# A change to a kernel

A Trainium2 kernel in raw Bass. Each change is traced through the code before it is run; then its result is given, and at the end why.

## The inputs

From the reference program:

~~~python
D_MODEL = 1024
BATCH = 1
SEQ = 256
DEPTH = 2
MIX_WIDTH = D_MODEL
LRU_WIDTH = MIX_WIDTH // 2
LRU_BLOCKS = 8
LRU_BLOCK_DIM = LRU_WIDTH // LRU_BLOCKS
CONV_WIDTH = 4
LRU_C = 8.0
N_HEADS = 8
HEAD_DIM = (MIX_WIDTH - LRU_WIDTH) // N_HEADS
N_KV = 2
Q_PER_KV = N_HEADS // N_KV
NSA_WIDTH = N_HEADS * HEAD_DIM
KV_WIDTH = N_KV * HEAD_DIM
N_BRANCHES = 3
CMP_BLOCK = 32
CMP_STRIDE = 16
SEL_BLOCK = 64
SEL_TOPN = 16
WINDOW = 512
Q_BLOCK = 128
FORCE_BONUS = 1e4
NEG = -1e30
PEER_HEADS = 8
PEER_KEYS = 128
PEER_TOPK = 16
PEER_KEY_DIM = 128
N_EXPERTS = PEER_KEYS * PEER_KEYS
PEER_CHUNK = 512
IN_SPLITS = (LRU_WIDTH, LRU_WIDTH, NSA_WIDTH, KV_WIDTH, KV_WIDTH, KV_WIDTH, KV_WIDTH, KV_WIDTH, KV_WIDTH, N_HEADS * N_BRANCHES)
IN_COLS = sum(IN_SPLITS)
ALPHA = (2 * DEPTH) ** 0.25
BETA = (8 * DEPTH) ** -0.25
LN_EPS = 1e-5
DEPTH_2 = 1
GRID_W = 64
CTX_LEN = 256
EPS = 1e-6
N_MOD = 6
MLA_V = 128
MLA_HEADS = D_MODEL // MLA_V
MLA_NOPE = 128
MLA_ROPE = 64
ROPE_BASE = 10000.0
def setup_inputs(seed=0):
    out = dict(first_inputs(seed))
    for name, value in second_inputs(seed + 1).items():
        if name != "x":
            out[name + "_2"] = value
    return out
def setup_inputs(seed=0):
    import zlib
    import numpy as np
    out = dict(_drawn_inputs(seed))
    spreads = {}
    factors = {'lru_ba': 8.0,
     'lru_bx': 7.646,
     'cmp_pos_k': 7.918,
     'cmpk_b1': 8.0,
     'cmpk_b2': 200.0,
     'cmpv_b1': 3.554,
     'gn_lru_g': 3.535,
     'gn_nsa_g': 3.478,
     'ctx_2': 3.578,
     'norm_mix_g_2': 8.0,
     'mla_q_norm_g_2': 8.0,
     'mla_kv_norm_g_2': 8.0,
     'hg_lb_logits_2': 4.856,
     'hg_norm_g_2': 6.984,
     'norm_ffn_g_2': 16.516,
     'b_router_2': 33.584,
     'b_gate_up_2': 64.0,
     'b_down_2': 200.0,
     'final_norm_g_2': 27.806}
    for name, (base, spread) in spreads.items():
        noise = np.random.default_rng([zlib.crc32(name.encode()), seed]).standard_normal(out[name].shape)
        drawn = base * np.exp(spread * noise) if base else spread * noise
        out[name] = jnp.asarray(drawn.astype(out[name].dtype))
    for name, factor in factors.items():
        out[name] = (out[name] * factor).astype(out[name].dtype)
    return out
~~~

## The kernel

This version passes the check below. Parts that the changes do not touch are left out, as marked.

~~~python
from contextlib import ExitStack
import numpy as np
import concourse.bass as bass
from concourse import mybir
F32 = mybir.dt.float32
BF16 = mybir.dt.bfloat16
F32R = mybir.dt.float32r
U32 = mybir.dt.uint32
I32 = mybir.dt.int32
ALU = mybir.AluOpType
ACT = mybir.ActivationFunctionType
AX = mybir.AxisListType
MUL, ADD, SUB, MAX, MIN, EQ = ALU.mult, ALU.add, ALU.subtract, ALU.max, ALU.min, ALU.is_equal
ALPHA = 4.0 ** 0.25
NSLOT = 3
PIECE = 4096
# ... lines 17 to 24 left out
EXTRA = 15
LEVELS = [64, 32, 16, 8, 4, 2, 1]
C_ID, C_ONE, C_IOTA, C_I16, C_PERM, C_VAL, C_E5, C_E6, C_CB, C_MF, C_MB, C_COS, C_SIN = (
    0, 128, 256, 384, 400, 528, 529, 530, 531, 771, 1027, 1283, 1539)
NC_COLS = 1795
(P_BIN, P_CW, P_CB, P_BA, P_BX, P_LAM, P_POSK, P_POSV, P_B1K, P_B2K, P_B1V, P_GL, P_GN, P_B2V, P_BTOK,
 P_W2K, P_W2V, P_SK, P_WA, P_WX) = (0, 16, 32, 36, 40, 44, 48, 80, 112, 113, 114, 115, 119, 123, 187,
                                    467, 595, 659, 915, 1427)
NP_COLS = 1939
# ... lines 34 to 46 left out
        self.sem, self.at, self.e, self.n, self.known = sem, at, None, 0, {}
    def begin(self, e):
        self.e, self.n, self.known = e, 0, {}
    def wait_ge(self, sem, n):
        if n > self.known.get(sem, 0):
            self.known[sem] = n
            if self.e is not None:
                self.e.wait_ge(sem, n)
    def settle(self, lag):
        self.wait_ge(self.sem, self.n - lag)
    def mark(self, *key):
        self.at.put(key if len(key) > 1 else key[0], self.sem, self.n)
class Tensor(Engine):
# ... lines 60 to 65 left out
    def mm(self, o, pairs):
        n = len(pairs)
        for i, (l, r) in enumerate(pairs):
            self.one(o, l, r, i == 0, i == n - 1, i == n - 1)
    def tr(self, o, src, ident):
        n = src.shape[0]
        if self.e is not None:
            self.e.transpose(o, src, ident[0:n, 0:n]).then_inc(self.sem, 1)
        self.n += 1
class Scalar(Engine):
    def act(self, o, i, f, bias=None, scale=1.0, acc=None):
        self.settle(0)
        kw = {}
        if bias is not None:
            kw["bias"] = bias
        if acc is not None:
            kw["accum_out"] = acc
        if self.e is not None:
            self.e.activation(o, i, f, scale=scale, **kw).then_inc(self.sem, 1)
        self.n += 1
class Vector(Engine):
    def tt(self, o, a, b, op, lag=0):
        self.settle(lag)
        if self.e is not None:
            self.e.tensor_tensor(o, a, b, op).then_inc(self.sem, 1)
        self.n += 1
    def ts(self, o, a, s1, s2, o1, o2, lag=0):
        self.settle(lag)
        if self.e is not None and o2 is None:
            self.e.tensor_scalar(o, a, s1, None, o1).then_inc(self.sem, 1)
        elif self.e is not None:
            self.e.tensor_scalar(o, a, s1, s2, o1, o2).then_inc(self.sem, 1)
        self.n += 1
    def stt(self, o, a, s, b, o1, o2, lag=0):
        self.settle(lag)
        if self.e is not None:
            self.e.scalar_tensor_tensor(out=o, in0=a, scalar=s, in1=b, op0=o1, op1=o2).then_inc(self.sem, 1)
        self.n += 1
# ... lines 104 to 113 left out
    def recip(self, o, i, lag=0):
        self.settle(lag)
        if self.e is not None:
            self.e.reciprocal(o, i).then_inc(self.sem, 1)
        self.n += 1
    def memset(self, o, v, lag=0):
        self.settle(lag)
        if self.e is not None:
            self.e.memset(o, v).then_inc(self.sem, 1)
        self.n += 1
    def scan(self, o, a, b, v, o1, o2, lag=0):
        self.settle(lag)
        if self.e is not None:
            self.e.tensor_tensor_scan(o, a, b, v, o1, o2).then_inc(self.sem, 1)
        self.n += 1
# ... lines 129 to 158 left out
class Sync(Engine):
    def dma(self, dst, src, sem):
        if self.e is not None:
            self.e.dma_start(dst, src).then_inc(sem, 16)
class Slots:
    def __init__(self, bufs, at):
        self.bufs, self.at, self.place = list(bufs), at, {}
        self.restart()
    def restart(self):
        self.n, self.tenant = 0, [None] * len(self.bufs)
    def take(self, *key):
        i = self.n % len(self.bufs)
        self.n += 1
        before, self.tenant[i], self.place[key] = self.tenant[i], key, i
        return self.bufs[i], self.at["back", before] if before else (None, 0)
    def of(self, *key):
        return self.bufs[self.place[key]] if key in self.place else self.bufs[0]
    def back(self, q, *key):
        self.at.put(("back", key), q.sem, q.n)
class Ring:
    def __init__(self, places, at):
        self.places, self.at, self.place = list(places), at, {}
        self.restart(len(places))
    def restart(self, first):
        self.tenant = [None] * (2 * len(self.places))
        self.in_turn(range(first))
    def in_turn(self, places):
        self.n, self.turns = 0, [2 * p + h for p in places for h in range(2)]
    def take(self, cols, *key):
        wide = cols > HALF
        if wide and self.n % 2:
            self.n += 1
        i = self.turns[self.n % len(self.turns)]
        self.n += 1 + wide
        before = [k for k in self.tenant[i:i + 1 + wide] if k]
        self.tenant[i:i + 1 + wide] = [key] * (1 + wide)
        self.place[key] = i
        return i, [self.at["back", k] for k in before]
    def half(self, i):
        return self.places[i // 2][:, i % 2 * HALF:]
    def of(self, *key):
        return self.half(self.place.get(key, 0))
# ... lines 201 to 203 left out
    def back(self, q, *key):
        self.at.put(("back", key), q.sem, q.n)
def bc(ap, axis, n):
    ap = ap.unsqueeze(axis)
    shape = list(ap.shape)
    shape[axis] = n
    return ap.broadcast_to(shape)
def build(nc, d, out):
    with ExitStack() as ctx:
# ... lines 213 to 216 left out
        at = Marks()
        P = Tensor(sem("pe_steps"), at)
        V = Vector(sem("dve_steps"), at)
        A = Scalar(sem("act_steps"), at)
        G = Vector(sem("pool_steps"), at)
        S = Sync(None, at)
        with nc.sbuf_tensor("ring", [128, NSLOT * PIECE], F32) as ring_t:
# ... lines 224 to 226 left out
        xT_t = sb("xT", 2048)
        cst = sb("cst", NC_COLS)
        pp = sb("pp", NP_COLS)
        mq = sb("mq", 64)
        mod_t = sb("mod", 96)
        sc_t = sb("sc", 256)
        mod = mod_t[:, :].rearrange("p (j v) -> p j v", v=2)
        sc = sc_t[:, :].rearrange("p (c r) -> p c r", r=32)
        ARENA = (212800 - 4 * (NSLOT * PIECE + 4096 + NC_COLS + NP_COLS + 416)) // 4 // 8 * 8
        with nc.sbuf_tensor("arena", [128, ARENA], F32) as arena:
# ... lines 237 to 241 left out
        x3 = xtok[:, :].rearrange("p (t n) -> p t n", t=2)
        xT = xT_t[:, :].rearrange("p (c t) -> p c t", c=8)
        top = [0]
        def ar(cols, dt=F32):
            a = top[0]
            top[0] += (cols + 7) // 8 * 8
            assert top[0] <= ARENA, (top[0], ARENA)
            return arena[:, a:a + cols]
        def ar3(a, b):
            return ar(a * b).rearrange("p (a b) -> p a b", a=a)
# ... lines 252 to 254 left out
        ones = cst[:, C_ONE:C_ONE + 128]
        iota = cst[:, C_IOTA:C_IOTA + 128]
        def par(c, n=1):
            return pp[:, c:c + n]
        ring = Ring([ring_t[:, i * PIECE:(i + 1) * PIECE] for i in range(NSLOT)], at)
        s_ring = [sem(f"ring{i}_landed") for i in range(2 * NSLOT)]
        fills = [0] * (2 * NSLOT)
        banks = Slots(bank, at)
        s_landed = {}
        s_out = sem("out_stored")
        def load(src, cols, *key):
            i, before = ring.take(cols, *key)
            load_at(i, before, src, cols, *key)
        def load_at(i, before, src, cols, *key):
            fills[i] += 1
            for s, n in before:
                S.wait_ge(s, n)
            S.dma(ring.half(i)[:, 0:cols], src, s_ring[i])
            at.put(("landed", key), s_ring[i], 16 * fills[i])
        def once(dst, src, *key):
            name = "_".join(str(k) for k in key)
            if name not in s_landed:
                s_landed[name] = sem(f"{name}_landed")
            S.dma(dst, src, s_landed[name])
            at.put(("landed", key), s_landed[name], 16)
# ... lines 280 to 292 left out
        def to_xT_act(tk, *key):
            for a in (0, 4):
                b = banks.of("xT", a, tk, *key)
                A.wait_ge(*at[("xT turned", a, tk, *key)])
# ... lines 297 to 307 left out
        def layer_norm_dve(form, z, ln, st, mv, dst, *key):
            for t in range(2):
# ... lines 310 to 315 left out
                V.wait_ge(*at["landed", ln])
# ... lines 317 to 324 left out
        xpad = ar3(4, 259)
        gT = ar3(4, 256)
        qT = ar3(4, 256)
        kT = ar3(4, 256)
        vtok = ar3(2, 256)
        gates = ar3(2, 24)
        alibi = ar3(8, 256)
        xc = ar3(4, 256)
        lr = ar3(4, 256)
# ... lines 334 to 345 stand in the diff
        sbuf = [ar3(8, 256) for _ in range(2)]
        pbuf = [ar4(2, 8, 128) for _ in range(2)]
        sts = [ar(32) for _ in range(2)]
# ... lines 349 to 388 stand in the diff
            P.wait_ge(s, n)
            P.wait_ge(*at["mod rows", j])
            P.tr(b[:, 0:128], mod_rows[j % 2], ident)
            P.mark("mod turned", j)
        def pe_mod(j):
# ... lines 394 to 397 left out
            P.wait_ge(*at["landed", ("w_mod", j)])
# ... lines 399 to 406 left out
        def dve_mod_turn(j):
            b = banks.of("modT", j)
            V.wait_ge(*at["mod turned", j])
            V.tt(mod[:, 4 * j:4 * j + 4, :], b[:, 0:128].rearrange("p (g r) -> p g r", g=4)[:, :, 0:2],
# ... lines 411 to 434 stand in the diff
            if br == 0:
                P.wait_ge(*at["kc", l])
            for g in range(2):
# ... lines 438 to 446 left out
        def pe_turns(l, i):
            tk, br = its[i]
            n_, nt = (15, 1) if br == 0 else (128, tk + 1)
            for kt in range(nt):
                for h0 in (0, 4):
                    b, (s, n) = banks.take("pT", l, i, kt, h0)
                    P.wait_ge(s, n)
                    P.wait_ge(*at["exp", l, i])
                    for h in range(h0, h0 + 4):
                        P.tr(b[0:n_, (h - h0) * 128:(h - h0) * 128 + 128],
                             sbuf[i % 2][:, h, kt * 128:kt * 128 + n_], ident)
# ... lines 458 to 464 stand in the diff
            P.wait_ge(*at["kz", l])
            w1 = ring.of("cmp_w1", l, n_)[:, 0:2048].rearrange("p (j e) -> p j e", j=32)
# ... lines 467 to 480 stand in the diff
            p_ = pbuf[i % 2]
            vo = (br - 1) * 128
# ... lines 483 to 486 left out
            if br == 0:
                P.wait_ge(*at["vc", l])
            for h in range(8):
                g = h // 4
                if br == 0:
                    pairs = [(p_[0:15, 0, h, :], vc[0:15, 64 * g:64 * g + 64])]
                else:
# ... lines 494 to 536 stand in the diff
                b, (s, n) = banks.take("tok", l, tk)
                P.wait_ge(s, n)
# ... lines 539 to 564 stand in the diff
                P.wait_ge(*at["osum", l])
# ... lines 566 to 572 stand in the diff
            lam = par(P_LAM, 4)
            V.wait_ge(*at["landed", ("pp", l)])
            V.ts(sp[:, 0:4], lam, -1.0, None, MUL, None)
            V.tt(sp[:, 4:8], lam, sp[:, 0:4], MIN)
            V.mark("lam", l)
            V.wait_ge(*at["lam exp", l])
# ... lines 579 to 586 left out
            V.tt(sp[:, 20:24], sp[:, 20:24], sp[:, 12:16], MUL)
            V.ts(sp[:, 0:4], sp[:, 0:4], 0.0, None, MAX, None)
            V.tt(sp[:, 20:24], sp[:, 20:24], sp[:, 0:4], ADD)
            V.ts(sp[:, 20:24], sp[:, 20:24], -8.0, None, MUL, None)
        def dve_scores(l, i):
# ... lines 592 to 598 stand in the diff
            if i >= 2:
                V.wait_ge(*at["s read", l, i - 2])
            for g in range(2):
                for j0 in range(0, 4, per):
# ... lines 603 to 605 left out
                    V.stt(s_[:, h0:h0 + per, 0:nk], b[:, 0:per * nk].rearrange("p (h k) -> p h k", h=per), 0.125,
                          bias[:, h0:h0 + per, :], MUL, ADD)
                    banks.back(V, "s", l, i, g, j0)
            V.red(st[:, 0:8], s_[:, :, 0:nk], MAX, neg=True)
            V.mark("max", l, i)
        def dve_values(l, i):
            tk, br = its[i]
# ... lines 613 to 619 stand in the diff
            b = banks.of("o", l, i)
            o3 = osum[:, tk, :].rearrange("p (h d) -> p h d", h=8)
            V.wait_ge(*at["o", l, i])
            V.tt(o3 if br == 1 else o_tmp, b[:, :].rearrange("p (h d) -> p h d", h=8), bc(st[:, 24:32], 2, 64), MUL)
            banks.back(V, "o", l, i)
            if br != 1:
                V.tt(o3, o3, o_tmp, ADD)
        def dve_add_out(l, k, col, tk, dh):
            zz = mz[:, tk, dh * 512:dh * 512 + 512]
# ... lines 629 to 691 stand in the diff
                        s = slice(64 * g, 64 * g + 64)
# ... lines 693 to 728 stand in the diff
                for c in range(4):
# ... lines 730 to 735 stand in the diff
            end_stage(V, "V", "mix", l)
        def act_exps(l, i):
            tk, br = its[i]
            s_, st = sbuf[i % 2], sts[i % 2]
            nk = 15 if br == 0 else 128 * (tk + 1)
            A.wait_ge(*at["max", l, i])
            for h in range(8):
                A.act(s_[:, h, 0:nk], s_[:, h, 0:nk], ACT.Exp, bias=st[:, h:h + 1], acc=st[:, 8 + h:9 + h])
            A.mark("exp", l, i)
        def act_turns(l, i):
            tk, br = its[i]
            n_, nt = (15, 1) if br == 0 else (128, tk + 1)
            if i >= 2:
                A.wait_ge(*at["o", l, i - 2])
            for kt in range(nt):
                for h0 in (0, 4):
                    A.wait_ge(*at["p turned", l, i, kt, h0])
                    A.act(pbuf[i % 2][0:n_, kt, h0:h0 + 4, :],
# ... lines 754 to 813 stand in the diff
                A.act(sqb, osum[:, tk, :], ACT.Square, acc=ss[:, 4 + tk:5 + tk])
            A.act(ss[:, 6:8], ss[:, 4:6], ACT.Sqrt, scale=1.0 / 512, bias=cst[:, C_E5:C_E5 + 1])
            A.mark("nsa rms", l)
            layer_norm_act(m_mv, "mix", l)
# ... lines 818 to 825 stand in the diff
        e16 = ar(512).bitcast(BF16).rearrange("p (c n d) -> p c n d", c=2, d=2)
        keys16 = ar(64).bitcast(BF16)
# ... lines 828 to 902 left out
        def pe_stage1(l, c):
            P.wait_ge(*at["landed", ("u", l, c // 2)])
            if c >= 2:
                P.wait_ge(*at["gelu", l, c - 2])
# ... lines 907 to 917 left out
        def pe_build(l, n):
# ... lines 919 to 921 left out
            P.wait_ge(*at["gates hot", l, n])
# ... lines 923 to 940 left out
        def pe_peer(l):
            after_stage(P, "mix", l)
            route_banks.restart()
            for j in range(4):
                P.wait_ge(*at["landed", ("wq", l, j)])
# ... lines 946 to 1040 left out
        def dve_gate(l, n):
            q, t0 = n // 16, n % 16 * 16
            V.wait_ge(*at["gelu", l, 32 * q + 31])
# ... lines 1044 to 1070 left out
        def dve_add_sum(l, tk, dh):
            ds_ = slice(dh * 512, dh * 512 + 512)
            V.wait_ge(*at["summed", l, tk, dh])
            V.stt(pz[:, tk, ds_], x3[:, tk, ds_], ALPHA, acc[2 * tk + dh][:, :], MUL, ADD)
        def dve_peer(l):
# ... lines 1076 to 1084 left out
            V.wait_ge(*at["gate exp", l])
# ... lines 1086 to 1128 left out
        def act_stage1(l, c):
            A.wait_ge(*at["up", l, c])
            if c >= ROUTED:
                A.wait_ge(*at["gates split", l])
# ... lines 1133 to 1136 left out
        def act_split_u(l, c):
            if c not in turn:
                return
            A.wait_ge(*at["landed", ("u", l, c // 2)])
# ... lines 1141 to 1150 left out
        def act_split_v(l, c):
            A.wait_ge(*at["landed", ("vt", l, c // 2)])
# ... lines 1153 to 1156 left out
        def act_peer(l):
# ... lines 1158 to 1160 left out
            for j in range(4):
                for hf in range(2):
                    A.wait_ge(*at["q", l, j, hf])
# ... lines 1164 to 1180 left out
            A.wait_ge(*at["gate logits", l])
# ... lines 1182 to 1291 left out
        def pe_task(kind, k, ct):
            P.wait_ge(*at["landed", ("w_hg", kind, k)])
# ... lines 1294 to 1305 left out
        def act_task(kind, k, ct):
# ... lines 1307 to 1316 left out
            else:
                if kind == "q" and k:
                    A.wait_ge(*at["unit weighed", 1])
                if kind in ("ga", "gb") and k:
                    A.wait_ge(*at["half", 0])
# ... lines 1322 to 1324 left out
        def sp_mixer():
# ... lines 1326 to 1340 left out
            for name in "PVAG":
                S.wait_ge(*at["attended", name])
# ... lines 1343 to 1357 left out
        def pe_project(n_ct, n_, ndc, rhs, *key):
            P.wait_ge(*at[("landed", key)])
# ... lines 1360 to 1399 left out
        def pe_mixer():
            banks.restart()
            after_stage(P, "peer", 1)
            P.wait_ge(*at["landed", ("qq",)])
# ... lines 1404 to 1415 left out
            P.wait_ge(*at["landed", ("w_kvb",)])
# ... lines 1417 to 1508 left out
            P.wait_ge(*at["half", 1])
            for c in range(8):
                j, ct = c // 4, c % 4
                P.wait_ge(*at["landed", ("w_o2", j)])
# ... lines 1513 to 1535 left out
        def dve_rms(dst, *key):
            V.wait_ge(*at["rms root", *key])
# ... lines 1538 to 1561 left out
        def dve_weigh_level(u, lv):
# ... lines 1563 to 1568 left out
            V.wait_ge(*at["level exp", u, lv])
# ... lines 1570 to 1572 left out
        def dve_keep(u, lv):
            r = units[u][1]
            V.wait_ge(*at["landed", ("hmask",)])
            V.wait_ge(*at["att cleared", u])
# ... lines 1577 to 2197 left out
        def dve_further_blocks():
            cnt, nx, end, beg = [ne[:, i, :] for i in range(4)]
            kk = iota[:, 0:EXTRA]
            ek, st, off = ex[:, 0:EXTRA], ex[:, 16:16 + EXTRA], ex[:, 32:32 + EXTRA]
# ... lines 2202 to 2462 left out
        at.counting = False
        block = ctx.enter_context(nc.Block())
        @block.sync
        def _(e):
# ... lines 2467 to 2470 left out
        def _(e):
# ... lines 2472 to 2474 left out
        def _(e):
# ... lines 2476 to 2478 left out
        def _(e):
# ... lines 2480 to 2482 left out
        def _(e):
# ... lines 2484 to 2498 left out
    for tk in range(2):
# ... lines 2500 to 2526 left out
def _layout(x):
# ... lines 2528 to 2533 left out
    tok = np.concatenate([np.arange(1920, 2048), np.arange(2176, 2328)])
# ... lines 2535 to 2539 left out
    pp = np.zeros((2, 128, NP_COLS), np.float32)
# ... lines 2541 to 2614 left out
~~~

## The check

Each version is built for the chip and then run in the instruction-level simulator with its race detector on. The run must end, and the outputs must be finite and agree with the reference within bounds. A version can fail by a data race, a semaphore race, a deadlock, NaN or inf, wrong values, a read of memory that it has not written, or a refusal by the build. The simulator fills memory that was never written with NaN and refuses most reads of bytes that still belong to an earlier tile.

## Change 1, to the kernel above

~~~diff
--- before.py
+++ after.py
@@ -334,12 +334,13 @@
         ig = ar3(4, 256)
         aa = ar3(4, 256)
         th = ar3(4, 256)
+        rt = ar3(4, 256)
         sp = ar(32)
         ss = ar(16)
         mz = ar3(2, 1024)
         m_lst = ar3(4, 6)
         m_mv = ar3(2, 4)
-        gk = ar(32)
+        gk = [ar(32)[:, 0:30] for _ in range(2)]
         kcT = ar(16)
         vc = ar(128)
         kzs = [ar(32 * 30).rearrange("p (j g c) -> p j g c", j=32, g=2) for _ in range(2)]
@@ -349,40 +350,42 @@
         mod_rows = [ar(128) for _ in range(2)]
         ylT = xpad[:, :, 0:256]
         ynT = qT
-        osum = xc.rearrange("p a b -> p (a b)").rearrange("p (t n) -> p t n", t=2)
-        o_tmp = lr[:, 0:2, :].rearrange("p a b -> p (a b)").rearrange("p (h d) -> p h d", h=8)
+        osum = ar3(2, 512)
+        o_tmp = ar3(8, 64)
         its = [(0, 1), (0, 2), (1, 1), (1, 2), (0, 0), (1, 0)]
         def in_dst(j, ct):
             return [xpad[:, ct, 3:259], gT[:, ct, :], qT[:, ct, :], kT[:, ct, :]][j]
         def mix_before(q, l):
             if l:
                 after_stage(q, "peer", l - 1)
-        def mix_first(q):
-            for k in ("cst", "x", "mq"):
-                q.wait_ge(*at["landed", (k,)])
+        def mix_first(q, l, *names):
+            if l == 0:
+                for k in names:
+                    q.wait_ge(*at["landed", (k,)])
         def sp_mixing(l):
             if l == 0:
                 once(xT, d["xT"].rearrange("(c p) t -> p c t", p=128), "xT")
-            for j in range(4):
-                load(d["w_inA"][l, j], 4096, "w_inA", l, j)
-                if j == 0:
-                    if l:
-                        S.wait_ge(*at["routed", l - 1])
-                    once(pp[:, :], d["pp"][l], "pp", l)
-                    if l == 0:
-                        once(cst[:, :], d["cst"], "cst")
-                        once(x3, d["x"].rearrange("(t p) n -> p t n", p=128), "x")
-                        once(mq[:, :], d["mq"], "mq")
+            load(d["w_inA"][l, 2], 4096, "w_inA", l, 2)
+            if l:
+                S.wait_ge(*at["routed", l - 1])
+            once(pp[:, :], d["pp"][l], "pp", l)
+            if l == 0:
+                once(mq[:, :], d["mq"], "mq")
+            load(d["w_inA"][l, 3], 4096, "w_inA", l, 3)
             load(d["w_inB"][l], 2240, "w_inB", l)
             mix_before(S, l)
             once(alibi, d["alibi"].rearrange("p (h k) -> p h k", h=8), "alibi", l)
+            if l == 0:
+                once(cst[:, :], d["cst"], "cst")
+                once(x3, d["x"].rearrange("(t p) n -> p t n", p=128), "x")
+            for j in range(2):
+                load(d["w_inA"][l, j], 4096, "w_inA", l, j)
+            for i in range(2):
+                load(d["cmp_w1"][l, i], 2048, "cmp_w1", l, i)
             for i in range(6):
                 load(d["w_mod"][6 * l + i], 4096, "w_mod", 6 * l + i)
-                if i < 2:
-                    load(d["cmp_w1"][l, i], 2048, "cmp_w1", l, i)
-                if i == 3:
-                    load(d["w_out"][l, 0], 4096, "w_out", l, 0)
-            load(d["w_out"][l, 1], 4096, "w_out", l, 1)
+            for k in range(2):
+                load(d["w_out"][l, k], 4096, "w_out", l, k)
             load(d["ln"][l, 0].partition_broadcast(128), 2048, "ln1", l)
         def pe_mod_turn(j):
             b, (s, n) = banks.take("modT", j)
@@ -411,24 +414,22 @@
                  bc(mq[:, 16 + 4 * j:20 + 4 * j], 2, 2), ADD)
             banks.back(V, "modT", j)
         def dve_mod(j):
-            if j == 0:
-                V.memset(sc, 0.0)
-                V.mark("sc cleared")
             if j % 6:
                 dve_mod_turn(j - 1)
             V.wait_ge(*at["mod", j])
             V.cp(mod_rows[j % 2], banks.of("mod", j)[:, 0:128])
             V.mark("mod rows", j)
             banks.back(V, "mod", j)
-        def act_mod(j):
-            if j == 0:
+        def act_silu(l):
+            if l == 0:
+                A.wait_ge(*at["landed", ("mq",)])
                 A.wait_ge(*at["sc cleared"])
                 A.act(sc[:, :, 0:2], mq[:, 0:16].rearrange("p (c v) -> p c v", v=2), ACT.Silu)
                 A.mark("silu c")
         def pe_scores(l, i):
             tk, br = its[i]
             nk = 15 if br == 0 else 128 * (tk + 1)
-            per = 4 if br == 0 else 2
+            per = 4 if nk <= 128 else 2
             for j in (2, 3):
                 P.wait_ge(*at["in act", l, j])
                 P.wait_ge(*at["in dve", l, j])
@@ -458,7 +459,6 @@
                     P.mark("p turned", l, i, kt, h0)
             P.mark("s read", l, i)
         def pe_compress(l, n_):
-            w2 = (P_W2K, P_W2V)[n_]
             b, (s, n) = banks.take("cmp", l, n_)
             P.wait_ge(s, n)
             P.wait_ge(*at["landed", ("cmp_w1", l, n_)])
@@ -467,14 +467,16 @@
             P.mm(b[0:64, 0:30], [(w1[:, j, :], kzs[n_][:, j, :, :]) for j in range(32)])
             P.mark("cmp", l, n_)
             ring.back(P, "cmp_w1", l, n_)
+        def pe_compressed(l, n_):
+            w2 = (P_W2K, P_W2V)[n_]
             b, (s, n) = banks.take("cmp2", l, n_)
             P.wait_ge(s, n)
             P.wait_ge(*at["cmp gelu", l, n_])
             if n_ == 0:
-                P.mm(b[:, 0:30], [(pp[0:64, w2:w2 + 128], gk[0:64, 0:30])])
+                P.mm(b[:, 0:30], [(pp[0:64, w2:w2 + 128], gk[0][0:64, :])])
             else:
                 for g in range(2):
-                    P.mm(b[0:15, 64 * g:64 * g + 64], [(gk[0:64, 15 * g:15 * g + 15], pp[0:64, w2:w2 + 64])])
+                    P.mm(b[0:15, 64 * g:64 * g + 64], [(gk[1][0:64, 15 * g:15 * g + 15], pp[0:64, w2:w2 + 64])])
             P.mark("cmp2", l, n_)
         def pe_values(l, i):
             tk, br = its[i]
@@ -494,43 +496,18 @@
                     pairs = [(p_[:, kt, h, :], vtok[:, kt, vo + 64 * g:vo + 64 * g + 64]) for kt in range(tk + 1)]
                 P.mm(b[:, h * 64:h * 64 + 64], pairs)
             P.mark("o", l, i)
-        def pe_project_out(l, k, yT, *made):
-            P.wait_ge(*at[made])
-            P.wait_ge(*at["landed", ("w_out", l, k)])
-            w = ring.of("w_out", l, k)[:, 0:PIECE].rearrange("p (c n) -> p c n", c=4)
-            for tk in range(2):
-                for dh in range(2):
-                    b, (s, n) = banks.take("out", l, k, tk, dh)
-                    P.wait_ge(s, n)
-                    P.mm(b[:, :], [(yT[:, c, tk * 128:tk * 128 + 128], w[:, c, dh * 512:dh * 512 + 512]) for c in range(4)])
-                    P.mark("out", l, k, tk, dh)
-            ring.back(P, "w_out", l, k)
-        def pe_mixing(l):
-            banks.restart()
-            mix_before(P, l)
-            if l == 0:
-                P.wait_ge(*at["landed", ("xT",)])
-                mix_first(P)
-            for j in range(4):
-                P.wait_ge(*at["landed", ("w_inA", l, j)])
-                w = ring.of("w_inA", l, j)[:, 0:PIECE].rearrange("p (c n) -> p c n", c=8)
-                for half in range(2):
-                    b, (s, n) = banks.take("in", l, j, half)
-                    P.wait_ge(s, n)
-                    for k in range(2):
-                        ct = half * 2 + k
-                        P.mm(b[:, k * 256:k * 256 + 256],
-                             [(w[:, dc, ct * 128:ct * 128 + 128], xT[:, dc, :]) for dc in range(8)])
-                    P.mark("in", l, j, half)
+        def pe_in(l, j, half):
+            P.wait_ge(*at["landed", ("w_inA", l, j)])
+            w = ring.of("w_inA", l, j)[:, 0:PIECE].rearrange("p (c n) -> p c n", c=8)
+            b, (s, n) = banks.take("in", l, j, half)
+            P.wait_ge(s, n)
+            for k in range(2):
+                ct = half * 2 + k
+                P.mm(b[:, k * 256:k * 256 + 256], [(w[:, dc, ct * 128:ct * 128 + 128], xT[:, dc, :]) for dc in range(8)])
+            P.mark("in", l, j, half)
+            if half:
                 ring.back(P, "w_inA", l, j)
-                if j == 1:
-                    P.wait_ge(*at["conv", l])
-                    for i, wcol in enumerate((P_WA, P_WX)):
-                        for ct in range(4):
-                            b, (s, n) = banks.take("gate", l, i, ct)
-                            P.wait_ge(s, n)
-                            P.mm(b[:, 0:256], [(par(wcol + 128 * ct, 128), xc[:, ct, :])])
-                            P.mark("gate", l, i, ct)
+        def pe_tok(l):
             P.wait_ge(*at["landed", ("w_inB", l)])
             w = ring.of("w_inB", l)[:, 0:2240].rearrange("p (c n) -> p c n", c=8)
             for tk in range(2):
@@ -539,26 +516,79 @@
                 P.mm(b[:, 0:280], [(xT[:, dc, tk * 128:tk * 128 + 128], w[:, dc, :]) for dc in range(8)])
                 P.mark("tok", l, tk)
             ring.back(P, "w_inB", l)
+        def pe_gates(l):
+            P.wait_ge(*at["conv", l])
+            for i, wcol in enumerate((P_WA, P_WX)):
+                for hf in range(2):
+                    b, (s, n) = banks.take("gate", l, i, hf)
+                    P.wait_ge(s, n)
+                    for k in range(2):
+                        ct = 2 * hf + k
+                        P.mm(b[:, 256 * k:256 * k + 256], [(par(wcol + 128 * ct, 128), xc[:, ct, :])])
+                    P.mark("gate", l, i, hf)
+        def pe_lru_sum(l):
+            b, (s, n) = banks.take("lru sum", l)
+            P.wait_ge(s, n)
+            P.wait_ge(*at["yl", l])
+            for tk in range(2):
+                P.mm(b[:, tk:tk + 1], [(th[:, ct, tk * 128:tk * 128 + 128], ones[:, 0:1]) for ct in range(4)])
+            P.mark("lru sum", l)
+        def pe_project_out(l, k, tk, yT, *made):
+            P.wait_ge(*at[made])
+            P.wait_ge(*at["landed", ("w_out", l, k)])
+            w = ring.of("w_out", l, k)[:, 0:PIECE].rearrange("p (c n) -> p c n", c=4)
+            for dh in range(2):
+                b, (s, n) = banks.take("out", l, k, tk, dh)
+                P.wait_ge(s, n)
+                P.mm(b[:, :], [(yT[:, c, tk * 128:tk * 128 + 128], w[:, c, dh * 512:dh * 512 + 512]) for c in range(4)])
+                P.mark("out", l, k, tk, dh)
+            if tk:
+                ring.back(P, "w_out", l, k)
+        def pe_mixing(l):
+            banks.restart()
+            mix_before(P, l)
+            mix_first(P, l, "xT")
+            for j in (2, 3):
+                for half in range(2):
+                    pe_in(l, j, half)
+            pe_tok(l)
             pe_scores(l, 0)
-            for i in range(6):
-                if i < 5:
-                    pe_scores(l, i + 1)
-                pe_turns(l, i)
-                pe_mod(6 * l + i)
-                if i < 2:
-                    pe_compress(l, i)
-                if i == 1:
-                    b, (s, n) = banks.take("lru sum", l)
-                    P.wait_ge(s, n)
-                    P.wait_ge(*at["yl", l])
-                    for tk in range(2):
-                        P.mm(b[:, tk:tk + 1], [(th[:, ct, tk * 128:tk * 128 + 128], ones[:, 0:1]) for ct in range(4)])
-                    P.mark("lru sum", l)
-                pe_values(l, i)
-                if i == 5:
-                    pe_mod_turn(6 * l + 5)
-                if i == 3:
-                    pe_project_out(l, 0, ylT, "yl", l)
+            pe_scores(l, 1)
+            for half in range(2):
+                pe_in(l, 0, half)
+            mix_first(P, l, "cst")
+            pe_turns(l, 0)
+            pe_turns(l, 1)
+            pe_scores(l, 2)
+            pe_values(l, 0)
+            pe_values(l, 1)
+            pe_gates(l)
+            pe_in(l, 1, 0)
+            pe_scores(l, 3)
+            pe_turns(l, 2)
+            pe_in(l, 1, 1)
+            pe_values(l, 2)
+            pe_turns(l, 3)
+            for n_ in range(2):
+                pe_compress(l, n_)
+            pe_values(l, 3)
+            pe_mod(6 * l)
+            for n_ in range(2):
+                pe_compressed(l, n_)
+            pe_mod(6 * l + 1)
+            pe_scores(l, 4)
+            pe_scores(l, 5)
+            pe_mod(6 * l + 2)
+            pe_turns(l, 4)
+            pe_mod(6 * l + 3)
+            pe_turns(l, 5)
+            pe_values(l, 4)
+            pe_mod(6 * l + 4)
+            pe_values(l, 5)
+            pe_mod(6 * l + 5)
+            pe_lru_sum(l)
+            pe_mod_turn(6 * l + 5)
+            pe_project_out(l, 0, 0, ylT, "yl", l)
             for tk in range(2):
                 b, (s, n) = banks.take("yT", l, tk)
                 P.wait_ge(s, n)
@@ -566,7 +596,9 @@
                 for c in range(4):
                     P.tr(b[:, c * 128:c * 128 + 128], osum[:, tk, c * 128:c * 128 + 128], ident)
                 P.mark("yT", l, tk)
-            pe_project_out(l, 1, ynT, "yn", l)
+            pe_project_out(l, 0, 1, ylT, "yl", l)
+            for tk in range(2):
+                pe_project_out(l, 1, tk, ynT, "yn", l)
             layer_norm_pe(x3, "mix", l)
             end_stage(P, "P", "mix", l)
         def dve_softplus(l):
@@ -592,7 +624,7 @@
             tk, br = its[i]
             s_, st = sbuf[i % 2], sts[i % 2]
             nk = 15 if br == 0 else 128 * (tk + 1)
-            per = 4 if br == 0 else 2
+            per = 4 if nk <= 128 else 2
             bias = cst[:, C_CB + tk * 120:C_CB + tk * 120 + 120].rearrange("p (h c) -> p h c", h=8) \
                 if br == 0 else alibi[:, :, 256 - nk:256]
             V.wait_ge(*at["landed", ("alibi", l)])
@@ -613,7 +645,6 @@
             st = sts[i % 2]
             V.wait_ge(*at["exp", l, i])
             V.recip(st[:, 16:24], st[:, 8:16])
-            V.wait_ge(*at["gates", l])
             V.tt(st[:, 24:32], st[:, 16:24], gates[:, tk, br:24:3], MUL)
             if br == 0 and tk == 0:
                 V.ts(st[:, 24:32], st[:, 24:32], cst[:, C_VAL:C_VAL + 1], None, MUL, None)
@@ -629,63 +660,16 @@
             V.wait_ge(*at["out", l, k, tk, dh])
             V.stt(zz, banks.of("out", l, k, tk, dh)[:, :], ss[:, col + tk:col + tk + 1], zz, MUL, ADD)
             banks.back(V, "out", l, k, tk, dh)
-        def dve_mixing(l):
-            mix_before(V, l)
-            V.memset(xpad[:, :, 0:3], 0.0)
-            if l == 0:
-                mix_first(V)
-            dve_softplus(l)
-            for j in range(4):
-                b = banks.of("in", l, j, 1)
-                V.wait_ge(*at["in", l, j, 1])
-                for k in range(2):
-                    V.ts(in_dst(j, 2 + k), b[:, k * 256:k * 256 + 256], par(P_BIN + 4 * j + 2 + k), None, ADD, None)
-                V.mark("in dve", l, j)
-                banks.back(V, "in", l, j, 1)
-                if j == 0:
-                    V.wait_ge(*at["in act", l, 0])
-                    for ct in range(4):
-                        for k in range(4):
-                            src = xpad[:, ct, k:k + 256]
-                            wj = par(P_CW + 4 * k + ct)
-                            if k == 0:
-                                V.ts(xc[:, ct, :], src, wj, par(P_CB + ct), MUL, ADD)
-                            else:
-                                V.stt(xc[:, ct, :], src, wj, xc[:, ct, :], MUL, ADD)
-                    V.mark("conv", l)
-                if j == 1:
-                    V.wait_ge(*at["r i", l])
-                    for ct in range(4):
-                        V.ts(lr[:, ct, :], lr[:, ct, :], sp[:, 20 + ct:21 + ct], None, MUL, None)
-                    V.tt(ig, ig, xc, MUL)
-                    V.mark("log a", l)
-                if j == 2:
-                    V.wait_ge(*at["tanh a", l])
-                    V.ts(lr, th, 1.0, None, ADD, None)
-                    V.recip(lr, lr)
-                    V.tt(lr, lr, th, MUL)
-                    V.mark("ratio", l)
-                    V.wait_ge(*at["root", l])
-                    V.tt(ig, ig, th, MUL)
-                    for ct in range(4):
-                        V.scan(xc[:, ct, :], aa[:, ct, :], ig[:, ct, :], 0.0, MUL, ADD)
-                    V.wait_ge(*at["gelu", l])
-                    V.tt(xc, xc, gT, MUL)
-                    V.tt(th, xc, xc, MUL)
-                    for ct in range(4):
-                        V.ts(ylT[:, ct, :], xc[:, ct, :], par(P_GL + ct), None, MUL, None)
-                    V.mark("yl", l)
-            for tk in range(2):
-                b = banks.of("tok", l, tk)
-                V.wait_ge(*at["tok", l, tk])
-                V.tt(vtok[:, tk, :], b[:, 0:256], par(P_BTOK, 256), ADD)
-                V.tt(gates[:, tk, :], b[:, 256:280], par(P_BTOK + 256, 24), ADD)
-                banks.back(V, "tok", l, tk)
-            V.mark("v", l)
-            dve_scores(l, 0)
+        def dve_in(l, j):
+            b = banks.of("in", l, j, 1)
+            V.wait_ge(*at["in", l, j, 1])
+            for k in range(2):
+                V.ts(in_dst(j, 2 + k), b[:, k * 256:k * 256 + 256], par(P_BIN + 4 * j + 2 + k), None, ADD, None)
+            V.mark("in dve", l, j)
+            banks.back(V, "in", l, j, 1)
+        def dve_windows(l):
+            V.wait_ge(*at["in act", l, 3])
             for n in range(2):
-                V.memset(kzs[n], 0.0)
-                V.wait_ge(*at["in act", l, 3])
                 for hf in range(2):
                     win = kT[:, n, hf * 16:hf * 16 + 240].rearrange("p (c j) -> p j c", j=16)
                     for g in range(2):
@@ -693,36 +677,115 @@
                         V.tt(kzs[n][s, hf * 16:hf * 16 + 16, g, :], win[s, :, :],
                              bc(par((P_POSK, P_POSV)[n] + hf * 16, 16), 2, 15)[s, :, :], ADD)
             V.mark("kz", l)
+        def dve_tok(l):
+            for tk in range(2):
+                b = banks.of("tok", l, tk)
+                V.wait_ge(*at["tok", l, tk])
+                V.tt(gates[:, tk, :], b[:, 256:280], par(P_BTOK + 256, 24), ADD)
+                V.tt(vtok[:, tk, :], b[:, 0:256], par(P_BTOK, 256), ADD)
+                banks.back(V, "tok", l, tk)
+            V.mark("v", l)
+        def dve_branch_gates(l):
+            V.wait_ge(*at["branch exp", l])
+            V.ts(gates, gates, 1.0, None, ADD, None)
+            V.recip(gates, gates)
+        def dve_conv(l):
+            V.wait_ge(*at["in act", l, 0])
+            for ct in range(4):
+                for k in range(4):
+                    src = xpad[:, ct, k:k + 256]
+                    wj = par(P_CW + 4 * k + ct)
+                    if k == 0:
+                        V.ts(xc[:, ct, :], src, wj, par(P_CB + ct), MUL, ADD)
+                    else:
+                        V.stt(xc[:, ct, :], src, wj, xc[:, ct, :], MUL, ADD)
+            V.mark("conv", l)
+        def dve_log_a(l):
+            V.wait_ge(*at["r i", l])
+            for ct in range(4):
+                V.ts(lr[:, ct, :], lr[:, ct, :], sp[:, 20 + ct:21 + ct], None, MUL, None)
+            V.mark("log a", l)
+            V.tt(ig, ig, xc, MUL)
+        def dve_ratio(l):
+            V.wait_ge(*at["tanh a", l])
+            V.ts(rt, th, 1.0, None, ADD, None)
+            V.recip(rt, rt)
+            V.tt(rt, rt, th, MUL)
+            V.mark("ratio", l)
+        def dve_recur(l):
+            V.wait_ge(*at["root", l])
+            V.tt(ig, ig, th, MUL)
+            for ct in range(4):
+                V.scan(xc[:, ct, :], aa[:, ct, :], ig[:, ct, :], 0.0, MUL, ADD)
+        def dve_lru_out(l):
+            V.wait_ge(*at["gelu", l])
+            V.tt(xc, xc, gT, MUL)
+            V.tt(th, xc, xc, MUL)
+            for ct in range(4):
+                V.ts(ylT[:, ct, :], xc[:, ct, :], par(P_GL + ct), None, MUL, None)
+            V.mark("yl", l)
+        def dve_compressed(l):
+            b = banks.of("cmp2", l, 0)
+            V.wait_ge(*at["cmp2", l, 0])
+            for g in range(2):
+                s = slice(64 * g, 64 * g + 64)
+                V.ts(kcT[s, 0:15], b[s, 15 * g:15 * g + 15], pp[s, P_B2K:P_B2K + 1], None, ADD, None)
+            V.mark("kc", l)
+            banks.back(V, "cmp2", l, 0)
+            b = banks.of("cmp2", l, 1)
+            V.wait_ge(*at["cmp2", l, 1])
+            V.tt(vc[0:15, :].rearrange("p (g d) -> p g d", g=2), b[0:15, 0:128].rearrange("p (g d) -> p g d", g=2),
+                 bc(pp[0:15, P_B2V:P_B2V + 64], 1, 2), ADD)
+            V.mark("vc", l)
+            banks.back(V, "cmp2", l, 1)
+        def dve_mixing(l):
+            mix_before(V, l)
+            V.memset(xpad[:, :, 0:3], 0.0)
+            for n in range(2):
+                V.memset(kzs[n], 0.0)
+            if l == 0:
+                V.memset(sc, 0.0)
+                V.mark("sc cleared")
+            dve_softplus(l)
+            dve_in(l, 2)
+            dve_windows(l)
+            dve_in(l, 3)
+            dve_tok(l)
+            mix_first(V, l, "cst", "x", "mq")
+            dve_scores(l, 0)
+            dve_scores(l, 1)
+            dve_branch_gates(l)
+            dve_in(l, 0)
+            dve_scores(l, 2)
+            dve_conv(l)
+            dve_values(l, 0)
+            dve_values(l, 1)
             V.ts(mz, x3, ALPHA, None, MUL, None)
-            for i in range(6):
-                if i < 5:
-                    dve_scores(l, i + 1)
-                dve_mod(6 * l + i)
-                if i == 0:
-                    b = banks.of("cmp2", l, 0)
-                    V.wait_ge(*at["cmp2", l, 0])
-                    for g in range(2):
-                        s = slice(64 * g, 64 * g + 64)
-                        V.ts(kcT[s, 0:15], b[s, 15 * g:15 * g + 15], pp[s, P_B2K:P_B2K + 1], None, ADD, None)
-                    V.mark("kc", l)
-                    banks.back(V, "cmp2", l, 0)
-                if i == 1:
-                    b = banks.of("cmp2", l, 1)
-                    V.wait_ge(*at["cmp2", l, 1])
-                    V.tt(vc[0:15, :].rearrange("p (g d) -> p g d", g=2), b[0:15, 0:128].rearrange("p (g d) -> p g d", g=2),
-                         bc(pp[0:15, P_B2V:P_B2V + 64], 1, 2), ADD)
-                    V.mark("vc", l)
-                    banks.back(V, "cmp2", l, 1)
-                    V.wait_ge(*at["lru rms", l])
-                    V.recip(ss[:, 2:4], ss[:, 0:2])
-                dve_values(l, i)
-                if i == 5:
-                    V.mark("osum", l)
-                    dve_mod_turn(6 * l + 5)
-                if i == 3:
-                    for tk in range(2):
-                        for dh in range(2):
-                            dve_add_out(l, 0, 2, tk, dh)
+            dve_log_a(l)
+            dve_scores(l, 3)
+            dve_in(l, 1)
+            dve_ratio(l)
+            dve_values(l, 2)
+            dve_recur(l)
+            dve_values(l, 3)
+            dve_mod(6 * l)
+            dve_compressed(l)
+            dve_mod(6 * l + 1)
+            dve_scores(l, 4)
+            dve_scores(l, 5)
+            dve_lru_out(l)
+            dve_mod(6 * l + 2)
+            dve_mod(6 * l + 3)
+            dve_values(l, 4)
+            dve_mod(6 * l + 4)
+            dve_values(l, 5)
+            V.mark("osum", l)
+            dve_mod(6 * l + 5)
+            V.wait_ge(*at["lru rms", l])
+            V.recip(ss[:, 2:4], ss[:, 0:2])
+            dve_mod_turn(6 * l + 5)
+            for dh in range(2):
+                dve_add_out(l, 0, 2, 0, dh)
             for tk in range(2):
                 b = banks.of("yT", l, tk)
                 V.wait_ge(*at["yT", l, tk])
@@ -730,6 +793,8 @@
                     V.ts(ynT[:, c, tk * 128:tk * 128 + 128], b[:, c * 128:c * 128 + 128], par(P_GN + c), None, MUL, None)
                 banks.back(V, "yT", l, tk)
             V.mark("yn", l)
+            for dh in range(2):
+                dve_add_out(l, 0, 2, 1, dh)
             V.wait_ge(*at["nsa rms", l])
             V.recip(ss[:, 8:10], ss[:, 6:8])
             layer_norm_dve(lambda tk, dh: dve_add_out(l, 1, 8, tk, dh), mz, ("ln1", l), m_lst, m_mv, x3, "mix", l)
@@ -754,60 +819,74 @@
                           banks.of("pT", l, i, kt, h0)[0:n_, :].rearrange("p (h t) -> p h t", h=4), ACT.Copy)
                     banks.back(A, "pT", l, i, kt, h0)
             A.mark("p", l, i)
+        def act_in(l, j):
+            b = banks.of("in", l, j, 0)
+            A.wait_ge(*at["in", l, j, 0])
+            for k in range(2):
+                A.act(in_dst(j, k), b[:, k * 256:k * 256 + 256], ACT.Identity, bias=par(P_BIN + 4 * j + k))
+            A.mark("in act", l, j)
+            banks.back(A, "in", l, j, 0)
+        def act_lru_gates(l):
+            for i, (bcol, dst) in enumerate(((P_BA, lr), (P_BX, ig))):
+                for hf in range(2):
+                    A.wait_ge(*at["gate", l, i, hf])
+                    for k in range(2):
+                        ct = 2 * hf + k
+                        A.act(dst[:, ct, :], banks.of("gate", l, i, hf)[:, 256 * k:256 * k + 256], ACT.Sigmoid, bias=par(bcol + ct))
+                    banks.back(A, "gate", l, i, hf)
+            A.mark("r i", l)
+        def act_decay(l):
+            A.wait_ge(*at["log a", l])
+            A.act(th, lr, ACT.Tanh, scale=-1.0)
+            A.mark("tanh a", l)
+            A.act(aa, lr, ACT.Exp)
+        def act_gelus(l):
+            A.wait_ge(*at["in dve", l, 1])
+            A.act(gT, gT, ACT.Gelu_apprx_tanh)
+            A.mark("gelu", l)
+            for i in range(2):
+                b1 = (P_B1K, P_B1V)[i]
+                A.wait_ge(*at["cmp", l, i])
+                A.act(gk[i][0:64, :], banks.of("cmp", l, i)[0:64, 0:30], ACT.Gelu_apprx_tanh, bias=pp[0:64, b1:b1 + 1])
+                A.mark("cmp gelu", l, i)
+                banks.back(A, "cmp", l, i)
         def act_mixing(l):
             mix_before(A, l)
-            if l == 0:
-                mix_first(A)
             A.wait_ge(*at["landed", ("pp", l)])
             A.wait_ge(*at["lam", l])
             A.act(sp[:, 8:12], sp[:, 4:8], ACT.Exp)
             A.mark("lam exp", l)
-            for j in range(4):
-                b = banks.of("in", l, j, 0)
-                A.wait_ge(*at["in", l, j, 0])
-                for k in range(2):
-                    A.act(in_dst(j, k), b[:, k * 256:k * 256 + 256], ACT.Identity, bias=par(P_BIN + 4 * j + k))
-                A.mark("in act", l, j)
-                banks.back(A, "in", l, j, 0)
-                if j == 1:
-                    A.wait_ge(*at["in dve", l, 1])
-                    A.act(gT, gT, ACT.Gelu_apprx_tanh)
-                    A.mark("gelu", l)
-                    for i, (bcol, dst) in enumerate(((P_BA, lr), (P_BX, ig))):
-                        for ct in range(4):
-                            A.wait_ge(*at["gate", l, i, ct])
-                            A.act(dst[:, ct, :], banks.of("gate", l, i, ct)[:, 0:256], ACT.Sigmoid, bias=par(bcol + ct))
-                            banks.back(A, "gate", l, i, ct)
-                    A.mark("r i", l)
-                    A.wait_ge(*at["log a", l])
-                    A.act(th, lr, ACT.Tanh, scale=-1.0)
-                    A.act(aa, lr, ACT.Exp)
-                    A.mark("tanh a", l)
-                if j == 2:
-                    A.wait_ge(*at["ratio", l])
-                    A.act(th, lr, ACT.Sqrt, scale=2.0)
-                    A.mark("root", l)
+            act_silu(l)
+            act_in(l, 2)
+            act_in(l, 3)
             A.wait_ge(*at["v", l])
-            A.act(gates, gates, ACT.Sigmoid)
-            A.mark("gates", l)
+            A.act(gates, gates, ACT.Exp, scale=-1.0)
+            A.mark("branch exp", l)
             act_exps(l, 0)
-            for i in range(6):
-                act_turns(l, i)
-                if i < 5:
-                    act_exps(l, i + 1)
-                act_mod(6 * l + i)
-                if i < 2:
-                    b1 = (P_B1K, P_B1V)[i]
-                    A.wait_ge(*at["cmp", l, i])
-                    A.act(gk[0:64, 0:30], banks.of("cmp", l, i)[0:64, 0:30], ACT.Gelu_apprx_tanh, bias=pp[0:64, b1:b1 + 1])
-                    A.mark("cmp gelu", l, i)
-                    banks.back(A, "cmp", l, i)
-                if i == 1:
-                    A.wait_ge(*at["lru sum", l])
-                    A.act(ss[:, 0:2], banks.of("lru sum", l)[:, 0:2], ACT.Sqrt, scale=1.0 / 512,
-                          bias=cst[:, C_E5:C_E5 + 1])
-                    A.mark("lru rms", l)
-                    banks.back(A, "lru sum", l)
+            act_exps(l, 1)
+            act_in(l, 0)
+            act_turns(l, 0)
+            act_turns(l, 1)
+            act_exps(l, 2)
+            act_lru_gates(l)
+            act_in(l, 1)
+            act_turns(l, 2)
+            act_decay(l)
+            act_exps(l, 3)
+            act_turns(l, 3)
+            act_gelus(l)
+            mix_first(A, l, "cst")
+            A.wait_ge(*at["ratio", l])
+            A.act(th, rt, ACT.Sqrt, scale=2.0)
+            A.mark("root", l)
+            act_exps(l, 4)
+            act_exps(l, 5)
+            act_turns(l, 4)
+            act_turns(l, 5)
+            A.wait_ge(*at["lru sum", l])
+            A.act(ss[:, 0:2], banks.of("lru sum", l)[:, 0:2], ACT.Sqrt, scale=1.0 / 512, bias=cst[:, C_E5:C_E5 + 1])
+            A.mark("lru rms", l)
+            banks.back(A, "lru sum", l)
             sqb = sbuf[0][:, 0:2, :].rearrange("p a b -> p (a b)")
             A.wait_ge(*at["osum", l])
             for tk in range(2):
@@ -818,8 +897,7 @@
             end_stage(A, "A", "mix", l)
         def pool_mixing(l):
             mix_before(G, l)
-            if l == 0:
-                mix_first(G)
+            mix_first(G, l, "cst", "x", "mq")
             end_stage(G, "G", "mix", l)
         top[0] = 0
         gsb = ar(768).bitcast(BF16).rearrange("p (k n d) -> p k n d", k=3, d=2)
~~~

### Trace

1. The diff in order.
- Arena: `rt` is new, `gk` becomes two views, and `osum` and `o_tmp` leave `xc`/`lr` for their own space. `sts`, `sbuf` and `pbuf` keep two entries each.
- `mix_first` gains names; `sp_mixing` loads w_inA 2, 3, w_inB, w_inA 0, 1, cmp_w1, w_mod, w_out.
- `act_mod` becomes `act_silu`; the `sc` memset moves to the start of `dve_mixing`.
- Scores use `per = 4 if nk <= 128` on both PE and DVE.
- `pe_compress` is split; `pe_in`, `pe_tok`, `pe_gates`, `pe_lru_sum` and a per-tk `pe_project_out` are new, and gate banks hold two tiles.
- Branch gates use Exp, +1 and a reciprocal; the `at["gates", l]` wait goes.
- The PE, DVE and ACT orders of the six attention iterations are rewritten.

2. Arena space. ARENA: 12288+4096+1795+1939+416 = 20534 columns, 82136 bytes; 212800-82136 = 130664 bytes, giving 32664 columns. Printed allocations: 4672 through `gates`, 6720 through `alibi`, 8768 through `lr`, 12864 through `rt`, 14992 through `m_mv`, 17120 through `kzs`, 25376 through `sts`, 25632 through `mod_rows`, 27168 through `o_tmp`. That is about 22 KB under the limit.

3. Ring. Three wide places: A2→p0, A3→p1, B→p2 (2240 columns, taken as wide), A0→p0, A1→p1, the two cmp_w1 →halves of p2, mod0→p0, mod1→p1, mod2→p2, mod3→p0, mod4→p1, mod5→p2, w_out →p0, p1. PE consumes them in that same order, so in layer 0 each `before` of these loads is returned by PE work ahead of the need. No cycle there.

4. First readers of constants. `ident` is first read in `pe_turns(l, 0)`, after `mix_first(P, l, "cst")`. `cst` on ACT is first read at the `lru rms` Sqrt, after `mix_first(A, l, "cst")`. DVE reads `C_CB`, `x3` and `mq` after its own `mix_first`. `act_silu` waits for `mq` and `sc cleared`. Some softplus lines are left out and are not judged.

5. Score banks. With nk = 128, 4*128 = 512 fp32 is exactly one 2 KiB bank, and DVE reads `b[:, 0:per * nk]`. The g loop is outside, so a bank holds only one KV group. The PE matmul lines are left out.

6. Gate banks. Two single matmuls go to columns 0:256 and 256:512 of one bank. Could the second start flag damage the first result? The Trainium skill's PSUM page says first_mm clears bits, not data, and the first tile needs no further accumulation. Values stay.

7. LRU chain. `tanh a` is now marked before `A.act(aa, lr, ACT.Exp)`. DVE then writes `rt`, leaving `lr` alone, and `dve_recur` waits for `root`, a later ACT count that covers `aa`. ACT overwrites `th` only after `ratio`. Ordered.

8. Branch gates: `v` → Exp in place → `branch exp` → +1 and reciprocal on DVE, ahead of every `dve_values`. 1/(1+exp(-x)) is the sigmoid, so the removed wait is replaced by DVE program order with `settle(0)`.

9. Bank rotation (eight banks assumed, the list being left out): in 2/3 take 0-3, tok 4-5, s0 6-7, s1 0-1, in0 2-3, pT0 4-5, pT1 6-7, s2 0-3, o0/o1 4-5, gates 6, 7, 0, 1. Every earlier tenant is returned by ACT or DVE work placed before what it would block: `dve_in(l, 0)` precedes `dve_scores(l, 2)`, for instance. In the middle, `root` needs cmp 0/1, which PE issues before values 3, while DVE needs `root` only after values 2. No deadlock appears.

10. The statistics tiles `sts[i % 2]` have no slot tracking. Iterations 0 and 2 both use `sts[0]`. Columns: 0:8 max (DVE), 8:16 exp sums (ACT `acc=st[:, 8 + h:9 + h]`), 16:24 reciprocals, 24:32 weights. Is iteration 0 finished with 8:16 before ACT writes them for iteration 2?
- DVE order: `dve_scores(l, 0)`, `dve_scores(l, 1)`, `dve_branch_gates`, `dve_in(l, 0)`, `dve_scores(l, 2)`, `dve_conv`, `dve_values(l, 0)`.
- `dve_scores(l, 2)` waits for `s read` 0 and then does `V.mark("max", l, 2)`. That mark counts nothing from `dve_values(l, 0)`.
- `dve_values(l, 0)` comes later and does `V.recip(st[:, 16:24], st[:, 8:16])`, having waited only for `exp` 0.

11. ACT order: exps 0, exps 1, `act_in(l, 0)`, turns 0, turns 1, `act_exps(l, 2)`. The last waits `A.wait_ge(*at["max", l, i])` and writes `sts[0][:, 8:16]`. Could another ACT wait cover the reciprocal? `act_in(l, 0)` waits for PE's `in` 0; turns 0 and 1 wait for PE's `p turned`. The `o` wait in `act_turns` applies only to i >= 2, so it comes after exps 2. PE has issued `pe_values(l, 0)` only after turns 1 and scores 2, and no PE bank wait up to turns 1 depends on `dve_values(l, 0)`. Nothing covers it.

12. The other side: does DVE wait for `exp` 2 before that reciprocal? No, and if it did the sums would be the wrong iteration's. The two accesses are unordered. Between `max` 2 and the reciprocal DVE runs the sixteen convolution instructions, so ACT's eight Exp instructions are free to start first. The old order had `dve_values(l, 0)` before `dve_scores(l, 2)`, so `max` 2 covered the read; the new order drops that.

13. Other pairs. `dve_scores(l, 3)` follows values 1, and scores 4/5 follow values 2/3, so their `max` marks cover the earlier reads. `pbuf` reuse is held by `o` i-2, `sbuf` reuse by `s read`. `mod_rows` reuse is held by `mod turned` j-1. `ynT` over `qT` follows all the score waits.

14. Weighing. Space, ring, banks and the LRU chain hold as printed. The first fault is in layer 0: ACT's accumulator write of iteration 2 into `sts[0][:, 8:16]` against DVE's reciprocal read for iteration 0, with no semaphore path. It is unordered on every schedule, and early ACT work would also corrupt the softmax sums. The race detector is expected to report it before any output comparison.

Verdict before the run: it fails with a data race (chance of passing: 4 in 100).

### Result

The version failed with a data race.

~~~text
RaceCondition: Single-core race (core 0)
READ(arena) without proper synchronization with prior op WRITE(arena) which is Activation instruction #30, but this READ is only synchronized with Activation instructions through #25.
Prior Instruction I-31470 : ACT Activation wait:S[act_steps]>=29 out=[dt.float32@arena_set+17120:[[32664, 128], [1, 256]], dt.float32@arena_set+25320:[[32664, 128], [1, 1]]] in=[dt.float32@arena_set+17120:[[32664, 128], [1, 256]], dt.float32@arena_set+25312:[[32664, 128], [1, 1]], 1, 0] func=ActivationFunctionType.Exp  update:S[act_steps]++1
Current Instruction I-24769 : DVE Reciprocal wait:S[dve_steps]>=78 out=[dt.float32@arena_set+25328:[[32664, 128], [1, 8]]] in=[dt.float32@arena_set+25320:[[32664, 128], [1, 8]]]  update:S[dve_steps]++1
~~~

## Why change 1 failed

Another version passed the same check. Against the failing version:

~~~diff
--- before.py
+++ after.py
@@ -346,7 +346,7 @@
         kzs = [ar(32 * 30).rearrange("p (j g c) -> p j g c", j=32, g=2) for _ in range(2)]
         sbuf = [ar3(8, 256) for _ in range(2)]
         pbuf = [ar4(2, 8, 128) for _ in range(2)]
-        sts = [ar(32) for _ in range(2)]
+        sts = [ar(32) for _ in range(6)]
         mod_rows = [ar(128) for _ in range(2)]
         ylT = xpad[:, :, 0:256]
         ynT = qT
@@ -622,7 +622,7 @@
             V.ts(sp[:, 20:24], sp[:, 20:24], -8.0, None, MUL, None)
         def dve_scores(l, i):
             tk, br = its[i]
-            s_, st = sbuf[i % 2], sts[i % 2]
+            s_, st = sbuf[i % 2], sts[i]
             nk = 15 if br == 0 else 128 * (tk + 1)
             per = 4 if nk <= 128 else 2
             bias = cst[:, C_CB + tk * 120:C_CB + tk * 120 + 120].rearrange("p (h c) -> p h c", h=8) \
@@ -642,7 +642,7 @@
             V.mark("max", l, i)
         def dve_values(l, i):
             tk, br = its[i]
-            st = sts[i % 2]
+            st = sts[i]
             V.wait_ge(*at["exp", l, i])
             V.recip(st[:, 16:24], st[:, 8:16])
             V.tt(st[:, 24:32], st[:, 16:24], gates[:, tk, br:24:3], MUL)
@@ -801,7 +801,7 @@
             end_stage(V, "V", "mix", l)
         def act_exps(l, i):
             tk, br = its[i]
-            s_, st = sbuf[i % 2], sts[i % 2]
+            s_, st = sbuf[i % 2], sts[i]
             nk = 15 if br == 0 else 128 * (tk + 1)
             A.wait_ge(*at["max", l, i])
             for h in range(8):
~~~

`sts = [ar(32) for _ in range(2)]` with `sts[i % 2]` gives iterations 0 and 2 the same statistics tile. The new DVE order issues `dve_scores(l, 2)`, then `dve_conv(l)`, and only then `dve_values(l, 0)`. `V.mark("max", l, 2)` therefore releases ACT's `act_exps(l, 2)` before DVE has read iteration 0's sums.

ACT count in layer 0: lam exp 1, silu 2, in 2 and 3 to 6, branch exp 7, exps 0 to 15, exps 1 to 23, in 0 to 25, turns 0 and 1 to 29. Number 30 is head 0 of iteration 2: 256 wide, accumulating into 25320 = 25312 + 8. DVE's `V.recip(st[:, 16:24], st[:, 8:16])` reads 25320 onward. Its latest ACT wait is `in act` 0, at 25, in `dve_conv`. `exp` 0 is only 15.

In the earlier kernel `dve_values(l, 0)` preceded `dve_scores(l, 2)`, so `max` 2 covered the read.

The repair gives six tiles, indexed `sts[i]` by all three users. No two iterations of a layer share sums, which cures the fault. Rule from the skill's overview: engines run in parallel and are ordered only by semaphores. A chip would be exposed too: the reciprocal could take iteration 2's sums (not run).

The trace in hindsight. The forecast was right. Steps 10 to 12 decided it: the shared `sts[0]`, `max` 2 marked before `dve_values(l, 0)`, and no ACT wait covering the reciprocal. Recounted and holding: 14992, 17120, 25376 and 27168 columns, about 22 KB free, sixteen convolution instructions, and score 2 on banks 0-3. The message's 17120 and 25312 confirm the arena sum. Step 3 treated 2240 columns as wide though `HALF` is left out, and step 9 assumed eight banks. The passing version keeps the orders those steps cleared, so its pass supports them in the simulator, along with step 13's `pbuf`, `sbuf`, `mod_rows` and `ynT` pairs. Its statistics pairs no longer share a tile there, so they rest on the printed order alone. Step 14 named no second fault.

To carry over. When work on a double-buffered tile is reordered across engines, check that the last read of iteration i is still issued before the mark that releases the other engine's write for i + 2. Do this for small statistics tiles as well as for the large buffers.
